# A change to a kernel

A Trainium2 kernel in raw Bass. Each change is traced through the code before it is run; then its result is given, and at the end why.

## The inputs

From the reference program:

~~~python
D_MODEL = 1024
BATCH = 1
SEQ = 2048
DEPTH = 1
DEC_BATCH = 1
DEC_SEQ = 32
PAST_LEN = 128
CHUNK = 64
POOL_WIDTH = D_MODEL // 2
POOL_GROUPS = 4
POOL_GROUP_DIM = POOL_WIDTH // POOL_GROUPS
POOL_WINDOWS = (2, 4, 8, 16)
POOL_HIST = max(POOL_WINDOWS) - 1
GMLP_WIDTH = D_MODEL // 2
GMLP_HEADS = 4
GMLP_HEAD_DIM = GMLP_WIDTH // GMLP_HEADS
GMLP_CHUNK = 128
N_BRANCH = 2
IN_COLS = POOL_WIDTH + 2 * GMLP_WIDTH + N_BRANCH * D_MODEL
N_GROUPS = 4
EXPERTS_PER_GROUP = 4
N_EXPERTS = N_GROUPS * EXPERTS_PER_GROUP
TOP_K = 2
D_EXPERT = D_MODEL // 2
DISPATCH_BLOCK = 256
EPS = 1e-6
kernel_name = "hybrid_pool_gmlp_hmoe_stream_step"
_drawn_inputs = setup_inputs
def setup_inputs(seed: int = 0) -> dict:
    key = jax.random.key(seed)
    ks = jax.random.split(key, 24)
    f32 = jnp.float32
    nrm = lambda k, s, sc: jax.random.normal(k, s, f32) * sc
    return {
        "x_prompt": nrm(ks[0], (BATCH, SEQ, D_MODEL), 1.0),
        "x_sample": nrm(ks[1], (DEC_BATCH, DEC_SEQ, D_MODEL), 1.0),
        "state_pool": nrm(ks[2], (DEPTH, DEC_BATCH, POOL_HIST, POOL_WIDTH), 0.5),
        "g_mix": 1.0 + nrm(ks[3], (DEPTH, D_MODEL), 0.02),
        "w_in": nrm(ks[4], (DEPTH, D_MODEL, IN_COLS), D_MODEL ** -0.5),
        "w_pool": nrm(ks[5], (DEPTH, POOL_GROUPS, POOL_GROUP_DIM, POOL_GROUP_DIM), POOL_GROUP_DIM ** -0.5),
        "pool_scale": 1.0 + nrm(ks[6], (DEPTH, POOL_WIDTH), 0.1),
        "g_v": 1.0 + nrm(ks[7], (DEPTH, GMLP_WIDTH), 0.02),
        "w_spatial": nrm(ks[8], (DEPTH, GMLP_HEADS, GMLP_CHUNK, GMLP_CHUNK), GMLP_CHUNK ** -0.5),
        "b_spatial": 1.0 + nrm(ks[9], (DEPTH, GMLP_HEADS, GMLP_CHUNK), 0.1),
        "w_up_pool": nrm(ks[10], (DEPTH, POOL_WIDTH, D_MODEL), POOL_WIDTH ** -0.5),
        "w_up_gmlp": nrm(ks[11], (DEPTH, GMLP_WIDTH, D_MODEL), GMLP_WIDTH ** -0.5),
        "w_out": nrm(ks[12], (DEPTH, D_MODEL, D_MODEL), D_MODEL ** -0.5),
        "g_ffn": 1.0 + nrm(ks[13], (DEPTH, D_MODEL), 0.02),
        "w_group": nrm(ks[14], (DEPTH, D_MODEL, N_GROUPS), D_MODEL ** -0.5),
        "b_group": nrm(ks[15], (DEPTH, N_GROUPS), 0.01),
        "w_router": nrm(ks[16], (DEPTH, D_MODEL, N_EXPERTS), D_MODEL ** -0.5),
        "b_router": nrm(ks[17], (DEPTH, N_EXPERTS), 0.01),
        "w_gate": nrm(ks[18], (DEPTH, N_EXPERTS, D_MODEL, D_EXPERT), D_MODEL ** -0.5),
        "w_up": nrm(ks[19], (DEPTH, N_EXPERTS, D_MODEL, D_EXPERT), D_MODEL ** -0.5),
        "w_down": nrm(ks[20], (DEPTH, N_EXPERTS, D_EXPERT, D_MODEL), D_EXPERT ** -0.5),
        "g_final": 1.0 + nrm(ks[21], (D_MODEL,), 0.02),
    }
def setup_inputs(seed=0):
    import zlib
    import numpy as np
    out = dict(_drawn_inputs(seed))
    spreads = {}
    factors = {'g_v': 2.829, 'g_ffn': 2.739, 'b_group': 8.0, 'b_router': 6.377, 'g_final': 2.745}
    for name, (base, spread) in spreads.items():
        noise = np.random.default_rng([zlib.crc32(name.encode()), seed]).standard_normal(out[name].shape)
        drawn = base * np.exp(spread * noise) if base else spread * noise
        out[name] = __import__('jax').numpy.asarray(drawn.astype(out[name].dtype))
    for name, factor in factors.items():
        out[name] = (out[name] * factor).astype(out[name].dtype)
    return out
~~~

## The kernel

This version passes the check below. Parts that the changes do not touch are left out, as marked.

~~~python
from contextlib import ExitStack
import concourse.bass as bass
from concourse import mybir
F32 = mybir.dt.float32
F32R = mybir.dt.float32r
BF16 = mybir.dt.bfloat16
I32 = mybir.dt.int32
U32 = mybir.dt.uint32
ALU = mybir.AluOpType
ACT = mybir.ActivationFunctionType
AX = mybir.AxisListType.X
P = 128
D = 1024
KD = D // P
SEQ = 2048
SAMPLE = 32
HALF = 512
# ... lines 18 to 20 left out
GROUP = 512
TPG = GROUP // P
NPROMPT = SEQ // GROUP
NT = SEQ // P + 1
NG, EPG = 4, 4
NE = NG * EPG
BPE = (SEQ + SAMPLE + P - 1) // P
NSLOT = NE * BPE
MINBLK = 2
# ... lines 30 to 35 stand in the diff
SPLITS_ACT = SPLITS - 1
LAST = NPROMPT - 1
WIDE = GROUP + SAMPLE
def products(nc, out, pairs):
    n = len(pairs)
    last = None
    for i, ((lh, ll), (rh, rl)) in enumerate(pairs):
        nc.tensor.matmul(out, lh, rh, start=(i == 0), stop=False)
        nc.tensor.matmul(out, lh, rl, start=False, stop=False)
        last = nc.tensor.matmul(out, ll, rh, start=False, stop=(i == n - 1))
    return last
def tiles_of(g):
# ... lines 48 to 51 left out
    return sum(len(tiles_of(q)) for q in range(g))
# ... lines 53 to 71 left out
def wait_apart(eng, s, value, passed):
    eng.wait_ge(s, value)
    eng.sem_inc(passed, 1)
# ... lines 75 to 79 left out
        self.rows, self.rows2 = tiles_of(g), tiles_of(g + 1)
        self.nt, self.nt2 = len(self.rows), len(self.rows2)
        self.first, self.first2 = tiles_before(g), tiles_before(g + 1)
# ... lines 83 to 99 left out
def build(nc, x_prompt, x_sample, state_pool, g_mix, w_in, w_pool, pool_scale, g_v, w_spatial, b_spatial,
          w_up_pool, w_up_gmlp, w_out, g_ffn, w_group, b_group, w_router, b_router, w_gate, w_up, w_down,
          g_final, y_prompt, y_sample, new_pool_prompt, new_pool_sample, new_v):
    outer = ExitStack()
    def sem(name):
        return outer.enter_context(nc.semaphore(name))
    def tiles(stack):
        def sb(name, shape, dt=F32):
            return stack.enter_context(nc.sbuf_tensor(name, shape, dt))
# ... lines 109 to 115 stand in the diff
        running = keep("running", [P, NE])
        iota16 = keep("iota16", [P, NE])
        blk_tab = keep("blk_tab", [P, 2 * NE], I32)
        gate_in, up_in, gf_in = sem("gate_in"), sem("up_in"), sem("gf_in")
        psum = [outer.enter_context(nc.psum_tensor(f"bank{b}", [P, 512], F32)) for b in range(8)]
        with ExitStack() as early:
            raw_gu = tiles(early)("raw_gate_up", [P, 2 * KD, HALF])
            gf = tiles(early)("gf", [P, D])
# ... lines 124 to 130 stand in the diff
    w_in, w_out = v["w_in"], v["w_out"]
    h_dram, hn_dram, slot_dram = v["h_dram"], v["hn_dram"], v["slot_dram"]
    bankA = [psum[5], psum[6]]
    bankR, bankC = psum[4], psum[7]
    bankV = [*psum[0:4], bankC]
    stack = ExitStack()
    with stack:
        sb = v["tiles"](stack)
# ... lines 139 to 141 left out
            s1 = v["tiles"](shared)
# ... lines 143 to 154 left out
        S = sb("S", [P, 4, WIDE])
        S_flat = S[:, :, :].rearrange("p a n -> p (a n)")
# ... lines 157 to 180 left out
        half_neg = sb("half_neg", [P, 1])
        TM = TPG + 1
        ss = sb("ss", [P, 3 * TM])
        ms = sb("ms", [P, 3 * TM])
        rs = sb("rs", [P, 3 * TM])
        VC, HC = TM, 2 * TM
# ... lines 187 to 189 left out
        inside = sb("inside", [P, TM, NG])
        el = sb("el", [P, TM, NE])
        gidx = sb("gidx", [P, TM])
        mask = sb("mask", [P, 2, TM, NE])
        msum = sb("msum", [P, TM, NE])
        rank = sb("rank", [P, TM, NE])
        pen = sb("pen", [P, TM, NG])
# ... lines 197 to 207 stand in the diff
        high7 = sb("high7", [P, 2, TM], I32)
        const_in, const_tr, const_ok, setup, dve_setup = (sem(s) for s in (
            "const_in", "const_tr", "const_ok", "setup", "dve_setup"))
        gmix_in, gv_in, tri_ok = sem("gmix_in"), sem("gv_in"), sem("tri_ok")
        x_first = [sem(f"x_first{t}") for t in range(TM)]
        passed_pool, passed_dve = sem("passed_pool"), sem("passed_dve")
# ... lines 214 to 273 left out
        def full(eng, ph, *key):
            b, q = ph.use(*key)
            eng.wait_ge(a_full[b], q + 1)
            return b
        def freed(eng, ph, *key):
            b, q = ph.use(*key)
            eng.wait_ge(a_free[b], q + 1)
        def panel_done(eng, ph, i):
# ... lines 282 to 290 left out
            elif i in (14, 16, 18):
                eng.wait_ge(half_used, 3 * ph.g + 2 + (i - 14) // 2)
                return
            elif i in (15, 17):
                eng.wait_ge(o_full, 2 * ph.first + (1 if i == 15 else 2) * ph.nt)
                return
            elif i == 19:
                eng.wait_ge(v_full, ph.first2 + ph.nt2)
                return
            else:
# ... lines 301 to 307 stand in the diff
        def _(sp):
            consts = [
                (wp_raw, v["w_pool"][0].rearrange("g c d -> c g d")),
                (wsp_raw, v["w_spatial"][0].rearrange("h i j -> i h j")),
                (bsp[:, :, :].rearrange("p h i -> p (h i)"),
                 v["b_spatial"].rearrange("a h i -> a (h i)").broadcast_to([P, HALF])),
                (gffn[:, :], v["g_ffn"].broadcast_to([P, D])),
# ... lines 315 to 321 left out
            def early_loads(i):
                if i == 0:
                    for t in range(TPG):
                        sp.dma_start(xb[:, t, :], x_prompt[0, t * P:(t + 1) * P, :]).then_inc(x_first[t], 16)
                        if t == 0:
                            sp.dma_start(gmix[:, :], v["g_mix"].broadcast_to([P, D])).then_inc(gmix_in, 16)
                    load_panel(PhaseOne(-1), 0)
                else:
                    sp.dma_start(xrow(TPG)[0:SAMPLE, :], x_sample[0, :, :]).then_inc(x_first[TPG], 16)
# ... lines 331 to 354 left out
            def body(ph):
# ... lines 356 to 376 left out
                if not ph.next:
                    panel_done(sp, ph, 12)
                    for k0, w, landed in ((0, v["w_gate"], v["gate_in"]), (KD, v["w_up"], v["up_in"])):
                        sp.dma_start(v["raw_gu"][:, k0:k0 + KD, :], w[0, 0].rearrange("(k p) f -> p k f", p=P))\
                            .then_inc(landed, 16)
                    store_h(ph, range(ph.nt))
            passes(body)
            sp.wait_ge(v_out, 16)
            sp.wait_ge(h_out, 16 * NT)
            for s in range(3):
                sp.wait_ge(hn_out[s], 16 * stores_of_hn(NPROMPT, s))
            for c, out in ((0, v["new_pool_prompt"]), (1, v["new_pool_sample"])):
                sp.wait_ge(hist_ok, c + 1)
                sp.dma_start(out[0, 0, :, :], histT[1:16, c, :]).then_inc(hist_out, 16)
            sp.wait_ge(hist_out, 32)
        @block.gpsimd
        def _(pool):
            nc.gpsimd.memset(state, 0.0).then_inc(setup, 1)
            nc.gpsimd.memset(half_neg[:, :], -0.5).then_inc(setup, 1)
# ... lines 396 to 401 stand in the diff
                           allow_small_or_imprecise_dtypes=True).then_inc(setup, 1)
            nc.gpsimd.iota(tok_all[:, :], pattern=[[P, NT]], base=0, channel_multiplier=1).then_inc(setup, 1)
            nc.gpsimd.memset(lg[:, :, 4:8], NEG).then_inc(setup, 1)
            nc.gpsimd.memset(running[:, :], 0.0).then_inc(setup, 1)
            nc.gpsimd.memset(msum[:, :, :], 0.0).then_inc(setup, 1)
            pool.wait_ge(setup, N_SETUP - 2)
            nc.gpsimd.affine_select(out=ident[:, :], in_=ones[:, :], compare_op=ALU.is_equal, fill=0.0, base=0,
                                    pattern=[[-1, P]], channel_multiplier=1).then_inc(setup, 1)
            nc.gpsimd.affine_select(out=upper[:, :], in_=ones[:, :], compare_op=ALU.is_gt, fill=0.0, base=0,
                                    pattern=[[1, P]], channel_multiplier=-1).then_inc(setup, 1)
            pool.dma_start(slot_dram.rearrange("(p n) o -> p n o", p=P), empty).then_inc(scattered, 16)
            for rows in (h_dram, hn_dram):
                pool.dma_start(rows[SEQ + SAMPLE:SEQ + SAMPLE + P, :], zero_rows).then_inc(spare_out, 16)
            def rsqrt(ms_sem, value, rows, col, done):
                pool.wait_ge(ms_sem, value)
                nc.gpsimd.tensor_tensor(rs[0:rows, col:col + 1], ms[0:rows, col:col + 1], half_neg[0:rows, :],
                                        ALU.pow).then_inc(done, 1)
            def scatter(ph):
                pool.wait_ge(dest_ok, ph.g + 1)
                wait_apart(pool, scattered, 16 + 32 * ph.first, passed_pool)
                for t in range(ph.nt):
                    r = ph.rows[t]
                    for c in range(2):
                        nc.gpsimd.indirect_dma_start(
                            out=slot_dram,
                            out_offset=bass.IndirectOffsetOnAxis(ap=dest[0:r, c, t:t + 1], axis=0),
                            in_=pay[0:r, c, t, :], in_offset=None).then_inc(scattered, 16)
            def body(ph):
# ... lines 430 to 440 left out
                if ph.pro:
                    pool.wait_ge(const_in, 16 * N_CONST)
                    nc.gpsimd.affine_select(out=wsp_raw, in_=wsp_raw, compare_op=ALU.is_ge, fill=0.0, base=0,
                                            pattern=[[0, 4], [-1, P]], channel_multiplier=1).then_inc(tri_ok, 1)
# ... lines 445 to 456 left out
        def _(act):
# ... lines 458 to 477 left out
            def squares_of_x(ph, tiles):
                if ph.nt2 and not ph.pro:
                    act.wait_ge(x_in, 16 * (ph.g + 1))
                for t in tiles:
# ... lines 482 to 486 left out
                    nc.scalar.activation(junk[0:r, :], xrow(t)[0:r, :], ACT.Square,
                                         accum_out=ss[0:r, t:t + 1]).then_inc(x_ss, 1)
            def body(ph):
# ... lines 490 to 541 left out
                if not ph.pro:
# ... lines 543 to 547 left out
                    for t in range(ph.nt):
# ... lines 549 to 552 left out
                        nc.scalar.activation(junk[0:r, :], h(t)[0:r, :], ACT.Square,
                                             accum_out=ss[0:r, HC + t:HC + t + 1]).then_inc(h_ss, 1)
# ... lines 555 to 560 left out
                for t in range(max(ph.nt, ph.nt2)):
                    if t < ph.nt2:
                        r = ph.rows2[t]
                        act.wait_ge(v_full, first2 + t + 1)
                        nc.scalar.activation(junk[0:r, 0:HALF], bankV[t][0:r, :], ACT.Square,
                                             accum_out=ss[0:r, VC + t:VC + t + 1]).then_inc(v_ss, 1)
# ... lines 567 to 606 left out
                def pa_high(m):
                    if m == 0 and not ph.pro:
                        act.wait_ge(h_out, 16 * (first + ph.nt))
                    for s, (lo_, hi_) in enumerate(ph.segs2):
                        b = full(act, ph, "pm", m, s)
                        nc.scalar.activation(pa[0][:, m, lo_:hi_], bankA[b][:, 0:hi_ - lo_], ACT.Copy,
                                             scale=pscale[:, m:m + 1]).then_inc(pa_hi, 1)
# ... lines 614 to 628 left out
        def _(dve):
            tt, ts, stt = nc.vector.tensor_tensor, nc.vector.tensor_scalar, nc.vector.scalar_tensor_tensor
            lo = lambda out, x, hi: tt(out, x, hi.bitcast(F32), ALU.subtract)
# ... lines 632 to 659 left out
            def mean(ss_sem, value, rows, col, width, done):
                dve.wait_ge(ss_sem, value)
                ts(ms[0:rows, col:col + 1], ss[0:rows, col:col + 1], 1.0 / width, EPS, ALU.mult, ALU.add)\
                    .then_inc(done, 1)
# ... lines 664 to 673 left out
            def rows_of_x(ph, t):
                r, num = ph.rows2[t], ph.first2 + t
                for c in range(2):
                    b = full(dve, ph, "x", t, c)
                    dve.wait_ge(xT_hi, 2 * num + c + 1)
                    lo(xT[1][:, 4 * c:4 * c + 4, t * P:t * P + r],
                       bankA[b][:, :].rearrange("p (k i) -> p k i", k=4)[:, :, 0:r],
                       xT[0][:, 4 * c:4 * c + 4, t * P:t * P + r]).then_inc(a_free[b], 1)
# ... lines 682 to 804 left out
            def place(ph):
# ... lines 806 to 836 left out
                for r, span in ph.spans():
                    stt(dest_f[0:r, :, span], low7[0:r, :, span], float(NSLOT), high7[0:r, :, span],
                        ALU.mult, ALU.add)
                    nc.vector.reciprocal(parts[0:r, 0, span], parts[0:r, 0, span])
                wait_apart(dve, scattered, 16 + 32 * ph.first, passed_dve)
                dve.drain()
                for r, span in ph.spans():
# ... lines 844 to 851 stand in the diff
                        last = stt(dest[0:r, c, span], rec[0:r, span, c], float(BPE), dest_f[0:r, c, span],
                                   ALU.mult, ALU.add)
                last.then_inc(dest_ok, 1)
            def body(ph):
# ... lines 856 to 860 left out
                else:
                    for i in range(2):
                        split(ph, i + 1)
                        for m in (2 * i, 2 * i + 1):
# ... lines 865 to 872 left out
                            lo(pb[1][:, m, 0:n], t1[:, 0:n], pb[0][:, m, 0:n]).then_inc(pb_ok, 1)
# ... lines 874 to 956 left out
        def _(pe):
# ... lines 958 to 973 left out
            def rows_of_x(ph, t):
                r, num = ph.rows2[t], ph.first2 + t
                pe.wait_ge(x_scaled, num + 1)
                for c in range(2):
                    b = take(ph, "x", t, c)
                    for k in range(4):
                        last = nc.tensor.transpose(bankA[b][:, k * P:k * P + r],
                                                   xrow(t)[0:r, (4 * c + k) * P:(4 * c + k + 1) * P],
                                                   ident[0:r, 0:r])
                    last.then_inc(a_full[b], 1)
# ... lines 984 to 987 left out
            def chunk(ph, i, c, name, m, src, ks, segs):
                wh_, wl_ = start_panel(ph, i)
                cols = slice(c * P, (c + 1) * P)
# ... lines 991 to 995 left out
            def token_major(ph, i, t, src, k0, rows, n_acc):
                wh_, wl_ = start_panel(ph, i)
                view = lambda w: w[:, :, :].rearrange("p (k a) n -> p k (a n)", a=2)
                cols = slice(t * P, t * P + rows)
# ... lines 1000 to 1028 left out
            def count(ph):
# ... lines 1030 to 1041 left out
            def spatial(ph, t):
                r = ph.rows2[t]
                pe.wait_ge(vn_ok, ph.first2 + t + 1)
                for hd in range(4):
                    cols = slice(hd * P, (hd + 1) * P)
# ... lines 1047 to 1132 left out
def phase_three(nc, v):
    sem, psum, ident, running, iota16 = (v[k] for k in ("sem", "psum", "ident", "running", "iota16"))
    blk_tab, hn_dram, slot_dram, h_dram = v["blk_tab"], v["hn_dram"], v["slot_dram"], v["h_dram"]
    raw_gu, gate_in, up_in = v["raw_gu"], v["gate_in"], v["up_in"]
    bankG, bankU, bankY = psum[0], psum[1:3], psum[3:5]
    bankX, bankH = psum[5:7], [psum[7], psum[0]]
    stack = ExitStack()
    with stack:
        sb = v["tiles"](stack)
        sb("place_of_raw_gate_up_and_gf", [P, 2 * KD * HALF + D])
        raw_d = sb("raw_d", [P, KH, D])
        gu = [sb("gu_hi", [P, 2 * KD, HALF], F32R), sb("gu_lo", [P, 2 * KD, HALF], F32R)]
        dn = [sb("dn_hi", [P, KH, D], F32R), sb("dn_lo", [P, KH, D], F32R)]
        x = sb("x_rows", [P, D])
        xT = [sb("ex_hi", [P, KD, P], F32R), sb("ex_lo", [P, KD, P], F32R)]
# ... lines 1148 to 1159 stand in the diff
        sums = [sb("sums0", [P, NE]), sb("sums1", [P, NE])]
        passed_pool = sem("passed_pool3")
# ... lines 1162 to 1168 stand in the diff
        ex_hi, ex_lo = sem("ex_hi"), sem("ex_lo")
        g_done, u1_done, sg_ok, hid_ok = (sem(n) for n in ("g_done", "u1_done", "sg_ok", "hid_ok"))
        gu_done = sem("gu_done")
# ... lines 1172 to 1181 stand in the diff
                if peel:
                    per_block(e, lo, lo, True)
                with eng.Fori(lo + 1 if peel else lo, hi) as j:
                    per_block(e, lo, j)
        with nc.Block() as block:
            @block.sync
            def _(sp):
                def load(e):
                    view = lambda w: w[0, bass.ds(e, 1), :, :].rearrange("a (k p) f -> p (a k) f", p=P)
                    sp.wait_ge(e_lo, SPLITS * e + (KD - SPLITS))
                    sp.dma_start(raw_gu[:, 0:KD, :], view(v["w_gate"])).then_inc(gate_in, 16)
                    sp.wait_ge(e_lo, SPLITS * e + (2 * KD - SPLITS))
                    sp.dma_start(raw_gu[:, KD:2 * KD, :], view(v["w_up"])).then_inc(up_in, 16)
                    sp.wait_ge(e_lo, SPLITS * e)
                    sp.dma_start(raw_d[:, :, :], view(v["w_down"])).then_inc(down_in, 16)
                sp.dma_start(v["gf"][:, :], v["g_final"].rearrange("(a n) -> a n", a=1).broadcast_to([P, D]))\
                    .then_inc(v["gf_in"], 16)
                sp.wait_ge(x_rows_in, 16)
                sp.dma_start(raw_d[:, :, :], v["w_down"][0, 0].rearrange("(k p) f -> p k f", p=P)).then_inc(down_in, 16)
                with sp.Fori(1, NE) as e:
# ... lines 1202 to 1267 stand in the diff
                    act.wait_ge(gate_in, 16 * e + 16)
# ... lines 1269 to 1277 stand in the diff
                            return
                        if k == 0:
                            act.wait_ge(down_in, 16 * e + 16)
# ... lines 1281 to 1287 stand in the diff
                    act.wait_ge(th_done, 2 * j + 1)
                    nc.scalar.activation(hT[0][:, 0:2, :], bankH[0][:, 0:2 * P].rearrange("p (k i) -> p k i", k=2),
                                         ACT.Copy).then_inc(hT_hi, 1)
# ... lines 1291 to 1306 stand in the diff
                copy = nc.vector.tensor_copy
                lo_half = lambda out, a, hi: tt(out, a, hi.bitcast(F32), ALU.subtract)
                for b in bankY:
                    last = nc.vector.memset(b[:, :], 0.0)
                last.then_inc(y_done, 1)
                ts(blk_i[:, :], running[:, :], float(P - 1), None, ALU.add)
# ... lines 1313 to 1327 left out
                copy(blk_tab[:, 0:NE], blk_f[:, :]).then_inc(tab_ok, 1)
                nc.vector.memset(sums[0][:, 0:1], 0.0).then_inc(hT_lo, 1)
                nc.vector.memset(sums[0][:, 1:2], 0.0).then_inc(gu_done, 1)
                def rows_low(count):
                    for c in range(2):
                        dve.wait_ge(ex_hi, count + c)
# ... lines 1334 to 1345 stand in the diff
                def hidden_low(c):
                    lo_half(hT[1][:, 2 * c:2 * c + 2, :], bankH[c][:, 0:2 * P].rearrange("p (k i) -> p k i", k=2),
                            hT[0][:, 2 * c:2 * c + 2, :]).then_inc(hT_lo, 1)
                def per_block(e, lo, j, first=False):
                    def down(k):
# ... lines 1351 to 1356 stand in the diff
                    dve.wait_ge(u1_done, j + 1)
                    tt(hid[:, 0:256], bankU[0][:, 0:256], sg[:, 0:256], ALU.mult).then_inc(hid_ok, 1)
                    down(0)
                    dve.wait_ge(hT_hi, 2 * j + 1)
# ... lines 1361 to 1366 stand in the diff
                        rows_low(2 * j + 3)
                    dve.wait_ge(hT_hi, 2 * j + 2)
                    hidden_low(1)
                    down(3)
# ... lines 1371 to 1376 stand in the diff
                    pe.wait_ge(x_rows_in, count)
                    for c in range(2):
                        for k in range(4):
                            last = nc.tensor.transpose(bankX[c][:, k * P:(k + 1) * P],
                                                       x[:, (4 * c + k) * P:(4 * c + k + 1) * P], ident[:, :])
                    last.then_inc(x_tr, 1)
# ... lines 1383 to 1393 left out
                def per_block(e, lo, j, first=False):
                    early = 5 if first else 0
                    up = lambda c, k: accumulate(bankU[c][:, 0:256], xT, k, gu, KD + k,
                                                 slice(c * 256, (c + 1) * 256), k, KD)
                    pe.wait_ge(ex_lo, 2 * j + 2)
                    pe.wait_ge(hT_lo, 2 * j + 1)
                    for k in range(KD):
                        pe.wait_ge(e_lo, SPLITS * e + k + 1)
                        last = accumulate(bankG[:, :], xT, k, gu, k, slice(0, HALF), k, KD)
                    last.then_inc(g_done, 1)
                    for k in range(KD):
                        pe.wait_ge(e_lo, SPLITS * e + KD + k + 1)
                        last = up(0, k)
                        if k < early:
                            up(1, k)
                    last.then_inc(u1_done, 1)
                    for k in range(early, KD):
                        last = up(1, k)
                        if k == (6 if first else 4):
                            pe.wait_ge(hid_ok, 2 * j + 1)
# ... lines 1414 to 1420 stand in the diff
                        if k == 2:
                            pe.wait_ge(hT_lo, 2 * j + 3)
                        for half in range(2):
                            last = accumulate(bankY[half][:, :], hT, k, dn, k, slice(half * HALF, (half + 1) * HALF),
                                              k, KH)
                        if k == 0:
                            pe.wait_ge(hid_ok, 2 * j + 2)
# ... lines 1428 to 1504 stand in the diff
_OUTS = [(1, SEQ, D), (1, SAMPLE, D), (1, 1, HIST, HALF), (1, 1, HIST, HALF), (1, 1, SAMPLE, HALF)]
def kernel(**inputs):
    import numpy as np
# ... lines 1508 to 1520 left out
~~~

## The check

Each version is built for the chip and then run in the instruction-level simulator with its race detector on. The run must end, and the outputs must be finite and agree with the reference within bounds. A version can fail by a data race, a semaphore race, a deadlock, NaN or inf, wrong values, a read of memory that it has not written, or a refusal by the build. The simulator fills memory that was never written with NaN and refuses most reads of bytes that still belong to an earlier tile.

## Change 1, to the kernel above

~~~diff
--- before.py
+++ after.py
@@ -30,6 +30,8 @@
 MAXBLK = (2 * (SEQ + SAMPLE)) // P + MINBLK * NE
 EPS = 1e-6
 NEG = -3.0e38
+FIELDS = 3
+NOWHERE = 1 << 20
 NPAN = 22
 PRE = 4
 SPLITS = 20
@@ -109,7 +111,7 @@
         return sb
     h_dram = nc.dram_tensor("h_rows", [SEQ + SAMPLE + P, D], F32).ap()
     hn_dram = nc.dram_tensor("hn_rows", [SEQ + SAMPLE + P, D], F32).ap()
-    slot_dram = nc.dram_tensor("slot_table", [P * NSLOT, 2], I32).ap()
+    slot_dram = nc.dram_tensor("slot_table", [P * NSLOT, FIELDS], I32).ap()
     with outer:
         keep = tiles(outer)
         ident = keep("ident", [P, P])
@@ -124,7 +126,6 @@
         shared = dict(locals())
         phase_one(nc, shared)
         phase_three(nc, shared)
-        phase_four(nc, shared)
 def phase_one(nc, v):
     sem, psum, ident, running, iota16 = (v[k] for k in ("sem", "psum", "ident", "running", "iota16"))
     x_prompt, x_sample = v["x_prompt"], v["x_sample"]
@@ -197,11 +198,12 @@
         rec = sb("rec", [P, TM, 2])
         exps = sb("exps", [P, TM, NG + 1])
         parts = sb("parts", [P, 2, TM])
-        pay = sb("pay", [P, 2, TM, 2], I32)
+        pay = sb("pay", [P, 2, TM, FIELDS], I32)
         dest_f = sb("dest_f", [P, 2, TM])
         dest = sb("dest", [P, 2, TM], I32)
         tok_all = sb("tok_all", [P, NT], I32)
-        empty = S_flat[:, D:D + 2 * NSLOT].rearrange("p (n o) -> p n o", o=2).bitcast(I32)
+        sample_all = sb("sample_all", [P, NT], I32)
+        empty = S_flat[:, D:D + FIELDS * NSLOT].rearrange("p (n o) -> p n o", o=FIELDS).bitcast(I32)
         zero_rows = S_flat[:, 0:D]
         histT = xb[0:16, 0:2, 0:HALF]
         low7 = sb("low7", [P, 2, TM], I32)
@@ -301,7 +303,7 @@
                 b, q = ph.use("a", 2 * (i - 20) + 1, len(ph.segs2) - 1)
             eng.wait_ge(a_full[b], q + 1)
         N_CONST = 10
-        N_SETUP = 13
+        N_SETUP = 16
         block_stack = ExitStack()
         block = block_stack.enter_context(nc.Block())
         @block.sync
@@ -396,6 +398,10 @@
             nc.gpsimd.memset(ones[:, :], 1.0).then_inc(setup, 1)
             nc.gpsimd.memset(zero_rows, 0.0).then_inc(setup, 1)
             nc.gpsimd.memset(empty[:, :, 1:2], 0).then_inc(setup, 1)
+            nc.gpsimd.memset(empty[:, :, 2:3], NOWHERE).then_inc(setup, 1)
+            nc.gpsimd.memset(sample_all[:, 0:NT - 1], NOWHERE).then_inc(setup, 1)
+            nc.gpsimd.iota(sample_all[:, NT - 1:NT], pattern=[[0, 1]], base=0, channel_multiplier=1)\
+                .then_inc(setup, 1)
             nc.gpsimd.iota(empty[:, :, 0:1], pattern=[[0, NSLOT], [0, 1]], base=SEQ + SAMPLE, channel_multiplier=1)\
                 .then_inc(setup, 1)
             nc.gpsimd.iota(iota16[:, :], pattern=[[1, NE]], base=0, channel_multiplier=0,
@@ -844,8 +850,9 @@
                     weight = pay[0:r, :, span, 1:2].rearrange("p c t o -> p c (t o)").bitcast(F32)
                     column = ph.token_column(span.start)
                     for c in range(2):
-                        nc.vector.tensor_copy(pay[0:r, c, span, 0:1].rearrange("p t o -> p (t o)"),
-                                              tok_all[0:r, column:column + span.stop - span.start])
+                        for field, table in ((0, tok_all), (2, sample_all)):
+                            nc.vector.tensor_copy(pay[0:r, c, span, field:field + 1].rearrange("p t o -> p (t o)"),
+                                                  table[0:r, column:column + span.stop - span.start])
                     nc.vector.tensor_copy(weight[:, 0, :], parts[0:r, 0, span])
                     tt(weight[:, 1, :], parts[0:r, 0, span], second(r, span), ALU.mult)
                     for c in range(2):
@@ -1148,12 +1155,18 @@
         sg = sb("sg", [P, HALF])
         hid = sb("hid", [P, HALF])
         hT = [sb("hT_hi", [P, KH, P], F32R), sb("hT_lo", [P, KH, P], F32R)]
-        y = sb("y_rows", [P, D])
-        slots = sb("slots", [P, NSLOT, 2], I32)
-        idx = sb("idx", [P, 2], I32)
-        idx_1 = sb("idx_1", [P, 2], I32)
-        idx_2 = sb("idx_2", [P, 2], I32)
-        idx_out = sb("idx_out", [P, 2], I32)
+        h_rows = sb("h_of_block", [P, D])
+        z = sb("z_rows", [P, D])
+        final = sb("final_rows", [P, D])
+        sq = sb("sq_junk", [P, D], BF16)
+        ssz = sb("ssz", [P, 1])
+        msz = sb("msz", [P, 1])
+        rsz = sb("rsz", [P, 1])
+        half_neg = sb("half_neg3", [P, 1])
+        slots = sb("slots", [P, NSLOT, FIELDS], I32)
+        idx = sb("idx", [P, FIELDS], I32)
+        idx_h = sb("idx_h", [P, FIELDS], I32)
+        idx_y = sb("idx_y", [P, FIELDS], I32)
         spare = sb("spare", [P, 2])
         blk_f = sb("blk_f", [P, NE])
         blk_i = sb("blk_i", [P, NE], I32)
@@ -1162,7 +1175,7 @@
         tab_ok = sem("tab_ok")
         down_in = sem("down_in")
         spare_ok = sem("spare_ok")
-        moved = sem("moved")
+        moved_h, moved_y = sem("moved_h"), sem("moved_y")
         e_hi, e_lo = sem("e_hi"), sem("e_lo")
         idx_ok, x_rows_in = sem("idx_ok"), sem("x_rows_in")
         x_tr = sem("x_tr")
@@ -1172,10 +1185,15 @@
         th_done, hT_hi = sem("th_done"), sem("hT_hi")
         hT_lo = sem("hT_lo")
         y_done = sem("y_done")
-        y_read = sem("y_read")
-        y_out = sem("y_out")
-        def experts(eng, per_expert, per_block, peel=False):
-            with eng.Fori(0, NE) as e:
+        slots_in, h_rows_in = sem("slots_in"), sem("h_rows_in")
+        z_ok, z_ss, z_ms, z_rs, final_ok = (sem(n) for n in ("z_ok", "z_ss", "z_ms", "z_rs", "final_ok"))
+        z_out, prompt_out, sample_out = sem("z_out"), sem("prompt_out"), sem("sample_out")
+        def experts(eng, per_expert, per_block, peel=False, skip_first=False):
+            if skip_first:
+                hi = eng.value_load(blk_tab[0:1, NE:NE + 1], min_val=MINBLK, max_val=MAXBLK)
+                with eng.Fori(1, hi) as j:
+                    per_block(0, 0, j)
+            with eng.Fori(1 if skip_first else 0, NE) as e:
                 lo = eng.value_load(blk_tab[0:1, bass.ds(e, 1)], min_val=0, max_val=MAXBLK - 1)
                 hi = eng.value_load(blk_tab[0:1, bass.ds(e + NE, 1)], min_val=1, max_val=MAXBLK)
                 per_expert(e, lo)
@@ -1202,66 +1220,93 @@
                     load(e)
             @block.gpsimd
             def _(pool):
-                pool.dma_start(slots[:, :, :], slot_dram.rearrange("(p n) o -> p n o", p=P)).then_inc(y_out, 16)
+                pool.dma_start(slots[:, :, :], slot_dram.rearrange("(p n) o -> p n o", p=P)).then_inc(slots_in, 16)
                 nc.gpsimd.memset(spare[:, :], 0.0).then_inc(spare_ok, 1)
-                for c in range(2):
-                    nc.gpsimd.memset(y[:, c * HALF:(c + 1) * HALF], 0.0).then_inc(y_read, 1)
-                for tile in (idx, idx_1):
-                    nc.gpsimd.iota(tile[:, 0:1], pattern=[[0, 1]], base=SEQ + SAMPLE, channel_multiplier=1)\
-                        .then_inc(spare_ok, 1)
-                    nc.gpsimd.memset(tile[:, 1:2], 0).then_inc(spare_ok, 1)
-                nc.gpsimd.memset(sg[:, :], 0.0).then_inc(x_tr, 1)
-                pool.wait_ge(spare_ok, 5)
-                pool.wait_ge(y_out, 16)
+                nc.gpsimd.memset(half_neg[:, :], -0.5).then_inc(spare_ok, 1)
+                nc.gpsimd.iota(idx_h[:, 0:1], pattern=[[0, 1]], base=SEQ + SAMPLE, channel_multiplier=1)\
+                    .then_inc(spare_ok, 1)
+                nc.gpsimd.memset(idx_h[:, 1:2], 0).then_inc(spare_ok, 1)
+                nc.gpsimd.memset(idx_h[:, 2:3], NOWHERE).then_inc(spare_ok, 1)
+                nc.gpsimd.memset(sg[:, :], 0.0).then_inc(spare_ok, 1)
+                pool.wait_ge(spare_ok, 6)
+                pool.wait_ge(slots_in, 16)
                 pool.wait_ge(tab_ok, 1)
-                def fetch_and_add(col, j):
-                    wait_apart(pool, x_tr, j + 1, passed_pool)
-                    nc.gpsimd.tensor_copy(idx_2[:, :], idx_1[:, :]).then_inc(moved, 1)
-                    wait_apart(pool, moved, 3 * j + 1, passed_pool)
-                    nc.gpsimd.tensor_copy(idx_1[:, :], idx[:, :]).then_inc(moved, 1)
-                    wait_apart(pool, moved, 3 * j + 2, passed_pool)
-                    if col is not None:
-                        nc.gpsimd.tensor_copy(idx[:, :], slots[:, col, :].rearrange("p n o -> p (n o)"))\
-                            .then_inc(idx_ok, 1)
-                        wait_apart(pool, idx_ok, j + 1, passed_pool)
-                        nc.gpsimd.indirect_dma_start(out=x[:, :], out_offset=None, in_=hn_dram,
-                                                     in_offset=bass.IndirectOffsetOnAxis(ap=idx[:, 0:1], axis=0))\
-                            .then_inc(x_rows_in, 16)
-                    wait_apart(pool, y_out, 16 * j + 16, passed_pool)
-                    nc.gpsimd.tensor_copy(idx_out[:, :], idx_2[:, :]).then_inc(moved, 1)
-                    wait_apart(pool, moved, 3 * j + 3, passed_pool)
-                    wait_apart(pool, y_read, 2 * j + 2, passed_pool)
-                    nc.gpsimd.indirect_dma_start(out=h_dram, in_=y[:, :], in_offset=None, compute_op=ALU.add,
-                                                 out_offset=bass.IndirectOffsetOnAxis(ap=idx_out[:, 0:1], axis=0))\
-                        .then_inc(y_out, 16)
+                def rows_of_h():
+                    nc.gpsimd.indirect_dma_start(out=h_rows[:, :], out_offset=None, in_=h_dram,
+                                                 in_offset=bass.IndirectOffsetOnAxis(ap=idx_h[:, 0:1], axis=0))\
+                        .then_inc(h_rows_in, 16)
+                def rows_of_x(col, j):
+                    nc.gpsimd.tensor_copy(idx[:, :], slots[:, col, :].rearrange("p n o -> p (n o)"))\
+                        .then_inc(idx_ok, 1)
+                    wait_apart(pool, idx_ok, j + 1, passed_pool)
+                    nc.gpsimd.indirect_dma_start(out=x[:, :], out_offset=None, in_=hn_dram,
+                                                 in_offset=bass.IndirectOffsetOnAxis(ap=idx[:, 0:1], axis=0))\
+                        .then_inc(x_rows_in, 16)
+                def store_z(n):
+                    wait_apart(pool, z_ok, 2 * n, passed_pool)
+                    nc.gpsimd.indirect_dma_start(out=h_dram, in_=z[:, :], in_offset=None,
+                                                 out_offset=bass.IndirectOffsetOnAxis(ap=idx_h[:, 0:1], axis=0))\
+                        .then_inc(z_out, 16)
+                def store_final(n):
+                    wait_apart(pool, z_ms, n, passed_pool)
+                    nc.gpsimd.tensor_tensor(rsz[:, :], msz[:, :], half_neg[:, :], ALU.pow).then_inc(z_rs, 1)
+                    wait_apart(pool, final_ok, n, passed_pool)
+                    wait_apart(pool, moved_y, n, passed_pool)
+                    for to, field, last, landed in ((v["y_prompt"], 0, SEQ - 1, prompt_out),
+                                                    (v["y_sample"], 2, SAMPLE - 1, sample_out)):
+                        nc.gpsimd.indirect_dma_start(
+                            out=to[0], in_=final[:, :], in_offset=None, bounds_check=last, oob_is_err=False,
+                            out_offset=bass.IndirectOffsetOnAxis(ap=idx_y[:, field:field + 1], axis=0))\
+                            .then_inc(landed, 16)
+                rows_of_x(slice(0, 1), 0)
+                rows_of_h()
+                nc.gpsimd.tensor_copy(idx_y[:, :], idx_h[:, :]).then_inc(moved_y, 1)
+                def next_h(n):
+                    store_z(n - 1)
+                    wait_apart(pool, z_out, 16 * n - 16, passed_pool)
+                    nc.gpsimd.tensor_copy(idx_h[:, :], idx[:, :]).then_inc(moved_h, 1)
+                    wait_apart(pool, moved_h, n - 1, passed_pool)
+                    rows_of_h()
+                def next_final(n):
+                    wait_apart(pool, prompt_out, 16 * n - 16, passed_pool)
+                    wait_apart(pool, sample_out, 16 * n - 16, passed_pool)
+                    nc.gpsimd.tensor_copy(idx_y[:, :], idx_h[:, :]).then_inc(moved_y, 1)
                 def per_block(e, lo, j):
                     col = nc.s_assert_within(pool.snap(e * BPE + j - lo), 0, NSLOT - 1,
                                               skip_runtime_bounds_check_because="an expert has at most BPE blocks")
-                    fetch_and_add(bass.ds(col, 1), j)
-                experts(pool, lambda e, lo: None, per_block)
+                    next_h(j + 1)
+                    store_final(j)
+                    next_final(j + 1)
+                    wait_apart(pool, x_tr, j, passed_pool)
+                    rows_of_x(bass.ds(col, 1), j)
+                experts(pool, lambda e, lo: None, per_block, skip_first=True)
                 total = pool.value_load(blk_tab[0:1, 2 * NE - 1:2 * NE], min_val=1, max_val=MAXBLK)
-                fetch_and_add(slice(0, 1), total)
-                fetch_and_add(None, total + 1)
-                wait_apart(pool, y_out, 16 * total + 48, passed_pool)
+                next_h(total + 1)
+                store_final(total)
+                next_final(total + 1)
+                wait_apart(pool, x_tr, total, passed_pool)
+                rows_of_x(slice(0, 1), total)
+                store_final(total + 1)
+                wait_apart(pool, z_out, 16 * total, passed_pool)
+                wait_apart(pool, x_rows_in, 16 * total + 16, passed_pool)
+                wait_apart(pool, prompt_out, 16 * total + 16, passed_pool)
+                wait_apart(pool, sample_out, 16 * total + 16, passed_pool)
             @block.scalar
             def _(act):
-                act.wait_ge(spare_ok, 5)
+                act.wait_ge(spare_ok, 6)
                 act.wait_ge(tab_ok, 1)
                 def use_sigmoid_table(c):
                     nc.scalar.activation(spare[:, c:c + 1], spare[:, c:c + 1], ACT.Sigmoid)
-                def rows_high(count, j2):
+                def rows_high(count):
                     act.wait_ge(x_tr, count)
                     for c in range(2):
                         nc.scalar.activation(xT[0][:, 4 * c:4 * c + 4, :],
                                              bankX[c][:, :].rearrange("p (k i) -> p k i", k=4), ACT.Copy)\
                             .then_inc(ex_hi, 1)
-                rows_high(2, None)
-                def weigh(j):
-                    act.wait_ge(y_done, j + 1)
-                    act.wait_ge(moved, 3 * j + 6)
-                    for c in range(2):
-                        nc.scalar.activation(y[:, c * HALF:(c + 1) * HALF], bankY[c][:, :], ACT.Copy,
-                                             scale=idx_out[:, 1:2].bitcast(F32)).then_inc(y_read, 1)
+                rows_high(1)
+                def square(n):
+                    act.wait_ge(z_ok, 2 * n)
+                    nc.scalar.activation(sq[:, :], z[:, :], ACT.Square, accum_out=ssz[:, 0:1]).then_inc(z_ss, 1)
                 def split(e, lo):
                     use_sigmoid_table(1)
                     act.wait_ge(gu_done, lo + 1)
@@ -1269,9 +1314,8 @@
                     for k in range(1, 2 * KD):
                         if k == KD:
                             act.wait_ge(up_in, 16 * e + 16)
-                        if k == KD + 6:
-                            weigh(lo)
                         nc.scalar.activation(gu[0][:, k, :], raw_gu[:, k, :], ACT.Copy).then_inc(e_hi, 1)
+                    square(lo + 1)
                 def per_block(e, lo, j, first=False):
                     def down(k):
                         if not first:
@@ -1281,7 +1325,7 @@
                         nc.scalar.activation(dn[0][:, k, :], raw_d[:, k, :], ACT.Copy).then_inc(e_hi, 1)
                     if not first:
                         use_sigmoid_table(0)
-                        weigh(j)
+                        square(j + 1)
                     act.wait_ge(g_done, j + 1)
                     nc.scalar.activation(sg[:, :], bankG[:, :], ACT.Sigmoid).then_inc(sg_ok, 1)
                     down(0)
@@ -1291,16 +1335,16 @@
                     down(1)
                     down(2)
                     if not first:
-                        rows_high(j + 3, j)
+                        rows_high(j + 2)
                     act.wait_ge(th_done, 2 * j + 2)
                     nc.scalar.activation(hT[0][:, 2:4, :], bankH[1][:, 0:2 * P].rearrange("p (k i) -> p k i", k=2),
                                          ACT.Copy).then_inc(hT_hi, 1)
                     down(3)
                     if first:
-                        rows_high(j + 3, j)
+                        rows_high(j + 2)
                 experts(act, split, per_block, peel=True)
                 total = act.value_load(blk_tab[0:1, 2 * NE - 1:2 * NE], min_val=1, max_val=MAXBLK)
-                weigh(total)
+                square(total + 1)
             @block.vector
             def _(dve):
                 tt, ts, stt = nc.vector.tensor_tensor, nc.vector.tensor_scalar, nc.vector.scalar_tensor_tensor
@@ -1334,12 +1378,29 @@
                         lo_half(xT[1][:, 4 * c:4 * c + 4, :], bankX[c][:, :].rearrange("p (k i) -> p k i", k=4),
                                 xT[0][:, 4 * c:4 * c + 4, :]).then_inc(ex_lo, 1)
                 rows_low(1)
+                dve.wait_ge(v["gf_in"], 16)
+                def add(n):
+                    dve.wait_ge(y_done, n)
+                    dve.wait_ge(h_rows_in, 16 * n)
+                    for c in range(2):
+                        cols = slice(c * HALF, (c + 1) * HALF)
+                        stt(z[:, cols], bankY[c][:, :], idx_h[:, 1:2].bitcast(F32), h_rows[:, cols],
+                            ALU.mult, ALU.add).then_inc(z_ok, 1)
+                def mean(n):
+                    dve.wait_ge(z_ss, n)
+                    ts(msz[:, :], ssz[:, :], 1.0 / D, EPS, ALU.mult, ALU.add).then_inc(z_ms, 1)
+                def scale(n):
+                    dve.wait_ge(z_rs, n)
+                    dve.wait_ge(moved_y, n)
+                    stt(final[:, :], z[:, :], rsz[:, 0:1], v["gf"][:, :], ALU.mult, ALU.mult).then_inc(final_ok, 1)
                 def split(e, lo):
                     dve.wait_ge(gate_in, 16 * e + 16)
                     dve.wait_ge(gu_done, lo + 1)
                     copy(gu[0][:, 0, :], raw_gu[:, 0, :])
                     dve.drain()
                     for k in range(2 * KD):
+                        if k == KD + 5:
+                            add(lo + 1)
                         if k:
                             dve.wait_ge(e_hi, SPLITS_ACT * e + k)
                         lo_half(gu[1][:, k, :], raw_gu[:, k, :], gu[0][:, k, :]).then_inc(e_lo, 1)
@@ -1351,6 +1412,9 @@
                         if first:
                             dve.wait_ge(e_hi, SPLITS_ACT * e + 2 * KD + k)
                             lo_half(dn[1][:, k, :], raw_d[:, k, :], dn[0][:, k, :]).then_inc(e_lo, 1)
+                    if not first:
+                        add(j + 1)
+                    mean(j + 1)
                     dve.wait_ge(sg_ok, j + 1)
                     tt(sg[:, :], bankG[:, :], sg[:, :], ALU.mult)
                     dve.drain()
@@ -1361,6 +1425,7 @@
                     hidden_low(0)
                     dve.wait_ge(gu_done, j + 2)
                     tt(hid[:, 256:512], bankU[1][:, 0:256], sg[:, 256:512], ALU.mult).then_inc(hid_ok, 1)
+                    scale(j + 1)
                     down(1)
                     down(2)
                     if not first:
@@ -1371,6 +1436,10 @@
                     if first:
                         rows_low(2 * j + 3)
                 experts(dve, split, per_block, peel=True)
+                total = dve.value_load(blk_tab[0:1, 2 * NE - 1:2 * NE], min_val=1, max_val=MAXBLK)
+                add(total + 1)
+                mean(total + 1)
+                scale(total + 1)
             @block.tensor
             def _(pe):
                 def rows_of_x(count):
@@ -1414,7 +1483,7 @@
                             hidden_transposed(0)
                     last.then_inc(gu_done, 1)
                     rows_of_x(16 * j + 32)
-                    pe.wait_ge(y_read, 2 * j + 4)
+                    pe.wait_ge(z_ok, 2 * j + 2)
                     pe.wait_ge(hT_lo, 2 * j + 2)
                     for k in range(KH):
                         pe.wait_ge(e_lo, SPLITS * e + 2 * KD + k + 1)
@@ -1428,77 +1497,6 @@
                             hidden_transposed(1)
                     last.then_inc(y_done, 1)
                 experts(pe, lambda e, lo: None, per_block, peel=True)
-def phase_four(nc, v):
-    sem, h_dram, gf, gf_in = v["sem"], v["h_dram"], v["gf"], v["gf_in"]
-    GROUPS = [(i * TPG * P, P, TPG) for i in range(NPROMPT)] + [(SEQ, SAMPLE, 1)]
-    LAST = NPROMPT
-    stack = ExitStack()
-    with stack:
-        sb = v["tiles"](stack)
-        sb("place_of_gf", [P, 2 * KD * HALF + D])
-        rows = [sb(f"final{i}", [P, tiles, D]) for i, (_, _, tiles) in enumerate(GROUPS)]
-        out = sb("out", [P, NT, D])
-        sq = sb("sq", [P, 2, D], BF16)
-        ss = sb("ss4", [P, NT])
-        ms = sb("ms4", [P, NT])
-        rs = sb("rs4", [P, NT])
-        half_neg = sb("half_neg4", [P, 1])
-        ss_ok, ms_ok, root_ok, out_ok, half_ok = (
-            sem(n) for n in ("ss_ok", "ms_ok", "root_ok", "out_ok", "half_ok"))
-        h_in = [sem(f"h_in{i}") for i in range((NT + 1) // 2)]
-        stored = sem("stored")
-        tiles_of = [(i, first, r, t) for i, (first, r, tiles) in enumerate(GROUPS) for t in range(tiles)]
-        def rows_view(a, first, r, tiles):
-            return a[first:first + tiles * r, :].rearrange("(t p) d -> p t d", p=r)
-        with nc.Block() as block:
-            @block.sync
-            def _(sp):
-                for i, (first, r, tiles) in enumerate(GROUPS):
-                    for t0 in range(0, tiles, 2):
-                        n = min(2, tiles - t0)
-                        sp.dma_start(rows[i][0:r, t0:t0 + n, :], rows_view(h_dram, first + t0 * r, r, n))\
-                            .then_inc(h_in[(i * TPG + t0) // 2], 16)
-            @block.gpsimd
-            def _(pool):
-                nc.gpsimd.memset(half_neg[:, :], -0.5).then_inc(half_ok, 1)
-                pool.wait_ge(half_ok, 1)
-                for n, (i, first, r, t) in enumerate(tiles_of):
-                    pool.wait_ge(ms_ok, n + 1)
-                    nc.gpsimd.tensor_tensor(rs[0:r, n:n + 1], ms[0:r, n:n + 1], half_neg[0:r, :], ALU.pow)\
-                        .then_inc(root_ok, 1)
-            def store(act, n):
-                i, first, r, t = tiles_of[n]
-                act.wait_ge(out_ok, n + 1)
-                to = v["y_prompt"][0, first + t * P:first + (t + 1) * P, :] if i < LAST else v["y_sample"][0, :, :]
-                act.dma_start(to, out[0:r, n, :]).then_inc(stored, 16)
-            @block.scalar
-            def _(act):
-                for n, (i, first, r, t) in enumerate(tiles_of):
-                    act.wait_ge(h_in[n // 2], 16)
-                    if n >= 2:
-                        act.wait_ge(ss_ok, n - 1)
-                    nc.scalar.activation(sq[0:r, n % 2, :], rows[i][0:r, t, :], ACT.Square,
-                                         accum_out=ss[0:r, n:n + 1]).then_inc(ss_ok, 1)
-                    if n >= 2:
-                        store(act, n - 2)
-                store(act, NT - 2)
-                store(act, NT - 1)
-                act.wait_ge(stored, 16 * NT)
-            @block.vector
-            def _(dve):
-                def scale(n):
-                    i, first, r, t = tiles_of[n]
-                    dve.wait_ge(root_ok, n + 1)
-                    nc.vector.scalar_tensor_tensor(out[0:r, n, :], rows[i][0:r, t, :], rs[0:r, n:n + 1],
-                                                   gf[0:r, :], ALU.mult, ALU.mult).then_inc(out_ok, 1)
-                dve.wait_ge(gf_in, 16)
-                for n, (i, first, r, t) in enumerate(tiles_of):
-                    dve.wait_ge(ss_ok, n + 1)
-                    nc.vector.tensor_scalar(ms[0:r, n:n + 1], ss[0:r, n:n + 1], 1.0 / D, EPS, ALU.mult, ALU.add)\
-                        .then_inc(ms_ok, 1)
-                    if n:
-                        scale(n - 1)
-                scale(NT - 1)
 _INS = ["x_prompt", "x_sample", "state_pool", "g_mix", "w_in", "w_pool", "pool_scale", "g_v", "w_spatial",
         "b_spatial", "w_up_pool", "w_up_gmlp", "w_out", "g_ffn", "w_group", "b_group", "w_router", "b_router",
         "w_gate", "w_up", "w_down", "g_final"]
~~~

### Trace

1. Hunks, in order.
 - Constants: `FIELDS = 3`, `NOWHERE = 1 << 20`.
 - `slot_dram` rows go from 2 to 3 words; the `phase_four` call is removed.
 - `pay` has three fields; `sample_all` is new; `empty` is a wider view of `S_flat`; `N_SETUP` is 16.
 - Pool setup gains two memsets and an iota.
 - `place` copies fields 0 and 2.
 - Phase three tiles: `h_rows`, `z`, `final`, `sq`, `ssz/msz/rsz`, `half_neg`, `idx_h`, `idx_y` replace `y` and the old index tiles.
 - Semaphores: `moved_h/moved_y`, `slots_in`, `h_rows_in`, the `z_*` set, `final_ok`, `prompt_out`, `sample_out`. `experts` gains `skip_first`.
 - The Pool program is rewritten. ACT swaps `weigh` for `square` and renumbers `rows_high`. DVE gains `add`, `mean`, `scale`. PE waits `z_ok` instead of `y_read`. `phase_four` is deleted.

2. Setup. BPE = 2207 // 128 = 17 and NSLOT = 272. `empty` ends at 1024 + 816 = 1840, and `S_flat` has 4*544 = 2176 columns. Printed setup increments: state, half_neg, ones, zero_rows, three on `empty`, two on `sample_all`, iota16, tok_all, lg, running, msum = 14, plus two selects = 16. `N_SETUP - 2` = 14 matches. 2^20 is exact in fp32, so the int32 copies keep it.

3. Payload. `sample_all` holds NOWHERE in columns 0..15 and the partition number in column 16, indexed by the same `column` as `tok_all`. The DVE wait for setup stands among left-out lines. `pay` is rewritten after `wait_apart(dve, scattered, ...)`. The scatter moves three words into three-word rows, and the untouched slots hold (2080+p, 0, NOWHERE), all three fields written before `empty` is stored. Closed.

4. Space in phase three, bytes per partition: 36864 place, 16384 raw_d, 65536 gu, 32768 dn, 4096 x, 8192 xT, 4096 sg and hid, 4096 hT, 12288 for h_rows, z and final, 2048 sq, 3264 slots: 189632, plus a few small tiles. The Trainium skill's SBUF page gives about 208 KiB usable, 212992. It fits by far more than 5 KiB. Phase one grows by about 108 bytes; its total cannot be formed.

5. Numbering. Item n=1 is a dummy: `bankY` zeroed, `y_done`=1, `idx_h` = spare rows, weight 0. PE block j makes `y_done` j+2, so `add(j+1)` handles block j-1. Pool at `per_block(j)` calls `next_h(j+1)`, which copies `idx` (still block j-1) into `idx_h`. At j=1: `store_z(1)` waits `z_ok` 2, `z_out` 16, copy, `moved_h` 1, gather. At j=5: `z_ok` 10, `z_out` 80, `moved_h` 5. With total T: `store_z(T)`, `z_out` 16T; exactly T stores, matching the last wait. The count of `idx_ok` is T+1 with the trailing dummy load.

6. x rows. The seed of `x_tr` by the `sg` memset is gone, so every count drops by one: `rows_high(1)`, `rows_high(j+2)`, and Pool's `x_tr, j`. PE block j waits `x_rows_in` 16j+32, that is load j+2, issued by Pool at block j+1 after `x_tr` j+1. Block j-1's transpose gave that value. For the last block the trailing `rows_of_x(slice(0, 1), total)` supplies it.

7. Does the new chain deadlock? PE in block j-1 increments `gu_done` to j+1 and then waits for x load j+1. Pool must first finish `store_final(j)`, which needs `final_ok` j from `scale(j)`. `scale(j)` sits in DVE block j-1 after `gu_done, j+1`, already given. It needs `z_rs` j, which Pool issues in `store_final(j)` after `z_ms` j (earlier in the same DVE block), and `moved_y` j, from the previous Pool trip. The only earlier wait is `z_ok` 2j, from `add(j)`. No cycle. In a peeled block `add(lo+1)` runs at k=13 of the split; ACT's e_hi stream needs nothing from it, and `square` comes after the stream. Tail: ACT squares T+1, DVE add/mean/scale T+1, Pool `store_final(T+1)`. Closed. Pool's `skip_first` covers j=1..hi-1 of expert 0, then experts 1..15; block 0 was loaded before the loop.

8. z, final, h_rows. `add(n+1)` overwrites z. Its readers: the store (`h_rows_in` 16(n+1) is issued after `z_out` 16n), ACT's square (`mean(n)` waited `z_ss` n), and DVE's own `scale(n)` (`y_done` n+1 follows PE's wait for `hT_lo` 2n+1, which `hidden_low(1)` gives after `scale(n)`). The read of z by `scale(n)` after its write on DVE is ordered through `z_rs` n, `z_ms`, `z_ss`, `z_ok` 2n, so the warning on the VectorE page about same-engine read-after-write is met. `final` is rewritten after `moved_y` n, which follows `prompt_out` and `sample_out` 16(n-1). `h_rows` is refilled after `z_ok` 2n. `msz`: Pool's read is covered by `z_rs` n-1. `ssz`: `z_ok` 2n follows `mean(n-1)`. `rsz`: `z_ms` n follows `scale(n-1)`.

9. Removed waits. `weigh` also kept ACT from overwriting `dn` before PE's last use. Now `square(lo+1)` waits `z_ok` 2lo+2, which follows `y_done` lo+1; DVE waits that directly in the split. PE overwrites `bankY` only after `z_ok, 2 * j + 2`, and ACT no longer touches those banks. The old DMA add becomes gather, add, store, with the next gather after `z_out`: the DMA page's demand that a dependent DMA wait on the earlier full semaphore is met.

10. Pool index tiles. `idx_y` is copied from `idx_h`, and the following `next_h` overwrites `idx_h` without a wait on `moved_y`. Is that a race? Both copies are Pool instructions over the same partitions. The Trainium skill's GPSIMD page says each core starts the next instruction after its own share, and the hazard named there is reading partitions a different core wrote. Here each core reads its partitions and later writes the same ones, so the order holds. On loop trips an `idx_ok` wait also falls between; on the first only the in-order queue does. A detector that disregarded that queue order would object. `idx` itself is guarded by `moved_h` and `x_tr`; DMA reads of `idx_h` by `z_out` and `z_ok`; `idx_y` by the two output semaphores.

11. Outputs. Every token is stored twice; the second store, after the first's `prompt_out`, carries both experts, because h was gathered after the first z landed. Prompt indices 0..2047 pass `bounds_check` 2047; sample tokens 2048..2079 and spares are dropped. Field 2 passes 0..31 only. One block holds one expert, so no row repeats. Sample tokens reach `y_sample` by partition number. Every row of both outputs is written. `gf` is loaded in phase three and DVE waits `gf_in` 16. Spare rows give z=0 and rsz about 1000, finite.

12. Operands: `stt` takes one PSUM input and one SBUF input with an fp32 pointer scalar; Pool's pow touches SBUF only; `sq` in BF16 with an fp32 accumulator. `spare_ok` counts six increments, and both waits ask for 6.

13. Weighing. No fault follows from the printed lines. The riskiest access is Pool's overwrite of `idx_h` after the `idx_y` copy, closed by each core's instruction order over `idx_y[:, :], idx_h[:, :]`; next is the bounds-checked scatter with dropped rows. The forecast is a pass.

Verdict before the run: it passes the check (chance of passing: 72 in 100).

### Result

The version failed with a data race.

~~~text
RaceCondition: Single-core race (core 0)
WRITE(idx_h) without proper synchronization with prior op READ(idx_h) which is Pool instruction #124, but this WRITE is only synchronized with Pool instructions through #121.
Prior Instruction I-10891 :  PL TensorCopy out=[dt.int32@idx_y_set:[[3, 128], [1, 3]]] in=[dt.int32@idx_h_set:[[3, 128], [1, 3]]]  update:S[moved_y]++1
Current Instruction I-10921 :  PL TensorCopy out=[dt.int32@idx_h_set:[[3, 128], [1, 3]]] in=[dt.int32@idx_set:[[3, 128], [1, 3]]]  update:S[moved_h]++1
~~~

## Trying a fix

Step 10 found this access and let queue order close it. Pool #124 is its first `idx_y` copy, `next_h(2)` the `idx_h` WRITE, known only through #121. A wait for `moved_y` of `n - 1` before that copy supplies the missing order; the other index tiles have theirs.

~~~diff
--- before.py
+++ after.py
@@ -1265,4 +1265,5 @@
                     store_z(n - 1)
                     wait_apart(pool, z_out, 16 * n - 16, passed_pool)
+                    wait_apart(pool, moved_y, n - 1, passed_pool)
                     nc.gpsimd.tensor_copy(idx_h[:, :], idx[:, :]).then_inc(moved_h, 1)
                     wait_apart(pool, moved_h, n - 1, passed_pool)
~~~

The first `idx_y` copy makes `moved_y` 1 and `next_final(n)` makes it n, so `next_h(n)` finds `n - 1` already issued: no deadlock, up to `next_h(total + 1)`. Every later increment follows the wait on Pool's queue. No space is added. The remaining risk is a second fault hidden by the first, such as the scatter with dropped `NOWHERE` rows or a left-out wait on `setup`. A pass is likely. Chance of passing: 77 in 100.

The patched version passed the check.

The run confirms that this wait cures the race the check reported; the patched version was not run on a chip. It is a real completion wait, and what it gives up is any start of the `idx_h` copy before the `idx_y` copy has completed. On later trips the `idx_ok` wait already stands between them, so one wait on `moved_y` right after the pre-loop copy would likely do.

## Why change 1 failed

The rule comes from the message: to this check, issue order on Pool is no synchronization. For it, a READ and a later WRITE of one tile by two Pool copies need a completion wait or an explicit drain between them, and a wait for a Pool compute instruction issued after the READ also serves, as `idx_ok` does on later trips.

Before the change `wait_apart(pool, moved, 3 * j + 1, passed_pool)` stood between the copy that read `idx_1` and the copy that overwrote it.

Here the message and the GPSIMD page part. The page's hazard is between different Q7 cores. Both copies cover 128 partitions of tiles with the same start, so core k reads and then overwrites only its own share, in order. By the page only the checker objects, and the added line satisfies it.

The trace in hindsight. Step 10 went wrong. It found the exact pair, saw that "on the first only the in-order queue does" order it, and noted that a detector disregarding that order "would object". It had already written "so the order holds" and let that stand, assuming that the check accepts the page's per-core reasoning.

The removed code pointed the other way: `fetch_and_add` waited for `moved` between its copies. `next_h` in the failing version has no such wait on `moved_y`, although it waits for `moved_h` after its own copy.

Step 13 repeated the error by taking core order as the closing line. The recounted waits in step 5 and the byte sum in step 4 stand. Step 7's "only earlier wait" leaves out `z_out` 16j and `moved_h` j in `next_h(j + 1)`; both are raised by work that Pool itself has already issued, so its finding of no cycle stands, and the patched version ran to its end.

To carry over. When a rewrite of Pool index copies drops a completion wait between a copy that reads a tile and the next copy that overwrites it, look for a replacement wait on the first trip too. This check did not accept Pool issue order, even where the GPSIMD page keeps both copies on the same cores.
